# A change to a kernel

A Trainium2 kernel in raw Bass. Each change is traced through the code before it is run; then its result is given, and at the end why.

## The inputs

From the reference program:

~~~python
D_MODEL = 1024
BATCH = 1
SEQ = 512
DEPTH = 2
N_MIXERS = 2
N_NSA_LAYERS = (DEPTH + 1) // 2
N_HGRN_LAYERS = DEPTH // 2
NSA_HEADS = 16
NSA_KV_GROUPS = 4
NSA_GROUP_SIZE = NSA_HEADS // NSA_KV_GROUPS
NSA_HEAD_DIM = D_MODEL // NSA_HEADS
NSA_Q_DIM = NSA_HEADS * NSA_HEAD_DIM
NSA_KV_DIM = NSA_KV_GROUPS * NSA_HEAD_DIM
NSA_IN_DIM = NSA_Q_DIM + 6 * NSA_KV_DIM + 3 * NSA_HEADS
CMP_BLOCK = 32
CMP_STRIDE = 16
SEL_BLOCK = 64
N_SELECT = 8
WINDOW = 512
Q_BLOCK = 32
FORCED_SCORE = 1.0e4
REL_BUCKETS = 32
REL_MAX_DISTANCE = 1024
HGRN_EXPAND = 128
HGRN_HEADS = D_MODEL // HGRN_EXPAND
HGRN_KEY_DIM = HGRN_EXPAND
HGRN_VALUE_DIM = D_MODEL // HGRN_HEADS
HGRN_F_DIM = HGRN_HEADS * HGRN_KEY_DIM
HGRN_IN_DIM = 2 * HGRN_F_DIM + 2 * D_MODEL
HGRN_CHUNK = 32
MOE_GROUPS = 4
MOE_EXPERTS_PER_GROUP = 4
MOE_EXPERTS = MOE_GROUPS * MOE_EXPERTS_PER_GROUP
MOE_TOP_K = 2
MOE_FF = 512
MOE_ROW_BLOCK = 128
NORM_EPS = 1e-6
HEAD_DIM = 64
D_FF = 2752
A_HEADS = 6
A_WIDTH = 384
def setup_inputs(seed=0):
    out = dict(first_inputs(seed))
    for name, value in second_inputs(seed + 1).items():
        if name != "x":
            out[name + "_2"] = value
    return out
def setup_inputs(seed=0):
    import zlib
    import numpy as np
    out = dict(_drawn_inputs(seed))
    spreads = {}
    factors = {'norm_g': 3.33,
     'nsa_q_gain': 8.0,
     'nsa_k_gain': 8.0,
     'nsa_cmp_pe': 6.578,
     'hgrn_lower_bounds': 7.655,
     'hgrn_out_gain': 6.9,
     'ffn1_norm_2': 3.292,
     'rwkv_a0_2': 2.866,
     'rwkv_k_k_2': 8.0,
     'rwkv_k_a_2': 4.81,
     'rwkv_ln_w_2': 5.805,
     'rwkv_ln_b_2': 8.0,
     'rwkv_vres_mu_2': 44.427,
     'rwkv_v0_2': 67.989,
     'dsa_kv_norm_2': 8.0,
     'ffn2_norm_2': 4.671,
     'final_norm_2': 22.117}
    for name, (base, spread) in spreads.items():
        noise = np.random.default_rng([zlib.crc32(name.encode()), seed]).standard_normal(out[name].shape)
        drawn = base * np.exp(spread * noise) if base else spread * noise
        out[name] = jnp.asarray(drawn.astype(out[name].dtype))
    for name, factor in factors.items():
        out[name] = (out[name] * factor).astype(out[name].dtype)
    return out
~~~

## The kernel

This version passes the check below. Parts that the changes do not touch are left out, as marked.

~~~python
from contextlib import ExitStack
import numpy as np
import concourse.bass as bass
from concourse import mybir
ALU = mybir.AluOpType
ACT = mybir.ActivationFunctionType
F32 = mybir.dt.float32
F32R = mybir.dt.float32r
I32 = mybir.dt.int32
AX = mybir.AxisListType.X
NEG = -1.0e30
BUCKET_STARTS = [0, 1, 2, 3, 4, 5, 6, 7, 8, 9, 10, 11, 12, 13, 14, 15, 16, 21, 27, 35, 46, 59, 77,
# ... lines 13 to 15 left out
ARENA = 26212
AEND = ARENA - 2048
# ... lines 18 to 44 left out
    def mark(self, *key):
        self.n += self.step
        if key:
            self.table[key] = self.n
        return self.sem, self.step
    def also(self, *key):
        self.table[key] = self.n
    def at(self, *key):
        return self.sem, self.table[key] if self.final else 0
# ... lines 54 to 56 left out
    def wait_ge(self, sem, value):
        if value > self.known.get(id(sem), 0):
            self.known[id(sem)] = value
            self.e.wait_ge(sem, value)
    def chain(self):
        self.wait_ge(self.sem, self.n)
# ... lines 63 to 76 left out
    def take(self, key, *ends):
        i = self.n % len(self.bufs)
        self.n += 1
        self.place[key], self.before_it[key], self.ends[i] = i, self.ends[i], ends
        return self.bufs[i]
    def buf(self, key):
        return self.bufs[self.place.get(key, 0)]
    def before(self, key):
        return [signal.at(*event) for signal, *event in self.before_it[key]]
# ... lines 86 to 93 left out
def build(nc, T, out):
    ctx = ExitStack()
    with ctx:
# ... lines 97 to 107 left out
        hT, hTr = (x[:, :].rearrange("p (k t) -> p k t", k=8) for x in (hflat, hflat_r))
# ... lines 109 to 114 left out
        tiny = sb("tiny", [128, 64])
        condz = sb("condz", [128, 8, 32])[:, :, :]
        arena, arena_r = both("arena", ARENA)
# ... lines 118 to 137 left out
        def ring(bufs):
            rings.append(Ring(bufs))
            return rings[-1]
# ... lines 141 to 147 left out
            def take(self, key, *ends):
                return all_banks.take((self.stage, key), *ends)
            def buf(self, key):
                return all_banks.buf((self.stage, key))
            def before(self, key):
                return all_banks.before((self.stage, key))
        def edge(eng, name):
            eng.also("edge", name)
            for other in (pe, act, dve, pool):
                if ("edge", name) in other.table:
                    eng.wait_ge(*other.at("edge", name))
# ... lines 159 to 163 left out
            def f(self, *shape, of=arena):
                n = int(np.prod(shape))
                assert self.at + n <= self.end, (self.at, n, self.end)
                ap = of[:, self.at:self.at + n]
                self.at += n
                if len(shape) == 2:
                    ap = ap.rearrange("p (a b) -> p a b", a=shape[0])
                if len(shape) == 3:
                    ap = ap.rearrange("p (a b c) -> p a b c", a=shape[0], b=shape[1])
                return ap
        def sm(name, a=0, b=None):
            o, w = SOFF[name]
            return small[:, o + a:o + (w if b is None else b)]
        def cn(name):
            o, w = COFF[name]
            return const[:, o:o + w]
        ident, ones, blk = cn("ident"), cn("ones"), cn("blk")
        eps, geps, ceps = tiny[:, 0:1], tiny[:, 1:2], tiny[:, 2:3]
        cond, corners = tiny[:, 8:16], tiny[:, 52:53]
        rs_col, rs_root = tiny[:, 44:48], tiny[:, 48:52]
        rs_row = arena[:, ARENA - 512:ARENA]
        pairs = ring([(wbuf_r[:, i * 1024:i * 1024 + 512], wbuf_r[:, i * 1024 + 512:i * 1024 + 1024])
                      for i in range(4)])
        class Cuts:
            def __init__(self, name, jobs):
                self.name, self.jobs = name, jobs
                self.pieces = [(j, off, w) for j, job in enumerate(jobs) for off, w in job[2]]
                self.next = None
            def last_piece(self, j):
                return max(i for i, piece in enumerate(self.pieces) if piece[0] == j)
        def tiles_job(src, kt=8, n=4):
            return (src, n * kt * 128, [(j * kt * 128 + k * 128, min(4, kt - k) * 128) for j in range(n)
                                        for k in range(0, kt, 4)])
        def rows_job(src, width):
            return (src, 8 * width, [(k * width, width) for k in range(8)])
# ... lines 199 to 225 left out
        def cut_lo(v, c, i):
            c, i = cut_at(c, i)
            if c is None:
                return
            j, off, w = c.pieces[i]
            src, _ = slots.buf((c.name, "job", j))
            hi, lo = pairs.buf((c.name, i))
            dve.wait_ge(*act.at(c.name, "hi", i))
            v.tensor_tensor(lo[:, 0:w], src[:, off:off + w], hi[:, 0:w].bitcast(F32), ALU.subtract) \
                .then_inc(*dve.mark(c.name, "lo", i))
        def lin3_pe(p, c, ps, pieces, name, count, rh, rl, end, kt=8, ready=None, first=0):
# ... lines 237 to 282 left out
        def rms_act(a, name, ps, m, dst, bias=None, split=False):
# ... lines 284 to 298 left out
        def rms_dve(v, name, m, dst, gain, bias=None, lo=None):
# ... lines 300 to 356 left out
        def norm_col_pe(p, m, ps):
            n = m.name
            bank = ps.take((n, "col"), (act, n, "root"))
            for e in ps.before((n, "col")):
                pe.wait_ge(*e)
            pe.wait_ge(*pool.at(n, "sum", 7))
            for t4 in range(4):
                t = p.matmul(bank[:, t4:t4 + 1], m.acc[:, t4 * 128:t4 * 128 + 128], ones[:, 0:1], start=True, stop=True,
                             skip_group_check=True)
            t.then_inc(*pe.mark(n, "col"))
# ... lines 367 to 378 left out
        def norm_row_pe(p, m, ps):
            n = m.name
            bank = ps.take((n, "row"), (act, n, "row"))
            for e in ps.before((n, "row")):
                pe.wait_ge(*e)
            pe.wait_ge(*dve.at(n, "diag"))
            p.matmul(bank, ones, m.diag.rearrange("p a b -> p (a b)"), start=True, stop=True, skip_group_check=True) \
                .then_inc(*pe.mark(n, "row"))
# ... lines 387 to 390 left out
        def group_pe(p, key, ps, mat, sq):
            bank = ps.take((*key, "ssq"), (act, *key, "root"))
            for e in ps.before((*key, "ssq")):
                pe.wait_ge(*e)
            pe.wait_ge(*act.at(*key, "sq"))
            p.matmul(bank[:, 0:sq.shape[-1]], mat, sq, start=True, stop=True, skip_group_check=True) \
                .then_inc(*pe.mark(*key, "ssq"))
        def group_act(a, key, ps, src, sq, rs, n):
            a.activation(sq, src, ACT.Square).then_inc(*act.mark(*key, "sq"))
            act.wait_ge(*pe.at(*key, "ssq"))
            a.activation(rs, ps.buf((*key, "ssq"))[:, 0:sq.shape[-1]], ACT.Sqrt, scale=1.0 / n, bias=eps) \
                .then_inc(*act.mark(*key, "root"))
        def group_dve(v, key, dst, src, rs, gain):
            dve.wait_ge(*act.at(*key, "root"))
            v.reciprocal(rs, rs).then_inc(*dve.mark())
            dve.chain()
            if gain is None:
                v.tensor_tensor(dst, src, rs, ALU.mult).then_inc(*dve.mark(*key, "normed"))
# ... lines 409 to 420 stand in the diff
            for j, sl in slices:
                src, arrived = slots.buf(("ada", j, sl)) if (j, sl) in late else pre.slices[sl]
                w = src.rearrange("p (k c) -> p k c", k=8)
                bank = ps.take(("ada", j, sl), (act, "ada row", j, sl))
# ... lines 425 to 467 left out
        ar = Arena()
        Rb = ar.f(16, 512)
        pre.slices = [(arena[:, 4096 + i * SLOT:4096 + (i + 1) * SLOT], weights_in[NSLOT + i]) for i in range(4)]
        ar = Arena(20480)
        pre.sq, pre.rs, pre.tmp = [ar.f(512), ar.f(512)], ar.f(512), [ar.f(512), ar.f(512)]
# ... lines 473 to 475 left out
        pre.ps = Banks("pre")
        pre.cuts = None
        def pre_sp(s, cuts):
# ... lines 479 to 481 left out
            for j, sl in early:
                dst, arrived = pre.slices[sl]
# ... lines 484 to 567 left out
                v.tensor_copy(pre.rrow[0:16, hf * 320:hf * 320 + 320], pre.ps.buf(("row", hf))[0:16, 0:320]) \
                    .then_inc(*dve.mark("pre", "row", hf))
        nsa = Stage("nsa")
        ar = Arena()
        ar.at = 8192
# ... lines 573 to 580 left out
        mark = ar.at
# ... lines 582 to 585 left out
        nsa.raw = [[ar.f(512), ar.f(512)] for _ in range(2)]
        ar.at = mark
        nsa.b1, nsa.b2 = ar.f(2048), ar.f(2048)
        nsa.cuts = Cuts("nsa", [tiles_job(T["nsa"][i]) for i in range(4)]
                        + [tiles_job(T["nsa"][5][:, 0:1024], n=1), rows_job(T["nsa"][4], 512)])
        nsa.ps = Banks("nsa")
# ... lines 592 to 785 left out
        ar.at = mark
# ... lines 787 to 792 left out
        att.ps = banks(0, 1, 2, 3, 4, 5)
# ... lines 794 to 972 left out
        def res_act(a, m, norm=None):
# ... lines 974 to 983 left out
        def res_dve(v, m, gate, norm=None):
# ... lines 985 to 1191 left out
        def moe_act(a, m, norm=None, cuts=None):
# ... lines 1193 to 1260 left out
        def moe_dve(v, m, norm=None, cuts=None):
# ... lines 1262 to 1437 left out
        ar = Arena()
        hg.v, hg.sf, hg.kx, hg.q, hg.g = ar.f(4, 1024), ar.f(8, 512), ar.f(8, 512), ar.f(8, 512), ar.f(8, 512)
        hg.lb, hg.oml = ar.f(8), ar.f(8)
        mark = ar.at
        hg.t1, hg.t2 = ar.f(8), ar.f(8)
        ar.at = mark
        hg.St = [ar.f(128) for _ in range(3)]
        hg.el = ar.f(4)
        hg.cuts = Cuts("hgrn", [rows_job(T["hgrn"][i], 512) for i in range(2)]
                       + [tiles_job(T["hgrn"][2 + i]) for i in range(6)])
        hg.ps = Banks("hgrn")
        ar = Arena(4096, 8192)
# ... lines 1450 to 1452 left out
        ar = Arena(4096)
        hg.sq, hg.rs = [ar.f(512) for _ in range(3)], [ar.f(512) for _ in range(3)]
        cum = hT
        hgx = ring(hg.X)
        def by4(x):
            return x.rearrange("p (a b) -> p a b", a=4)
# ... lines 1459 to 1709 left out
        def hg_scan_act(a):
# ... lines 1711 to 1717 left out
            def root(h):
# ... lines 1719 to 1737 left out
        def ffn_plan(l, w, name, resid):
# ... lines 1739 to 1741 left out
            jobs = []
# ... lines 1743 to 1751 left out
        def ffn_pe(p, m):
            n, nm = m.name, m.norm
            pieces = iter(range(len(m.cuts.pieces)))
            def emptied(part):
                return lambda i: (dve, n, "up" if i % 2 else "gate", part, i // 2)
            def normed(k):
# ... lines 1758 to 1763 left out
            for part, kt in enumerate(m.kt):
                if part:
                    lin3_pe(p, m.cuts, m.ps, pieces, (n, "gu", part), 2 * kt, hTr, nm.lo, emptied(part))
                lin3_pe(p, m.cuts, m.ps, pieces, (n, "down", part), 8, m.gh, m.gl, lambda i: (dve, n, "down", part, i), kt,
                        ready=lambda k: dve.at(n, "g lo", part, k))
# ... lines 1769 to 1798 left out
        def ffn_dve(v, m, then):
# ... lines 1800 to 1818 left out
            for part, kt in enumerate(m.kt):
                for i in range(2 * kt):
# ... lines 1821 to 1826 left out
                    else:
                        dve.wait_ge(*act.at(m.norm.name, "row"))
# ... lines 1829 to 1840 left out
            if then is not fin.norm:
                norm_dve(v, then, 7)
        vfirst = arena[:, AEND:AEND + 1536].rearrange("p (a b) -> p a b", a=3)
        def mix_plan(l):
# ... lines 1845 to 1904 stand in the diff
            m.bh_flat, m.kh_flat = flat(m.bh), flat(m.kh)
            m.snap = [(m.bh_flat if i < 4 else m.kh_flat)[:, i % 4 * 384:i % 4 * 384 + 384] for i in range(8)]
            m.ps = Banks(m.name)
# ... lines 1908 to 1913 stand in the diff
                sp.wait_ge(*eng.at("edge", m.name + " shift"))
            s.dma_start(m.decay, T["ret"]).then_inc(*decay_in.mark(m.name))
            s.dma_start(m.rot, T["rot"]).then_inc(*decay_in.mark(m.name))
        def mix_proj_pe(p, m):
# ... lines 1918 to 1998 stand in the diff
                    .then_inc(*pool.mark(n, "log decay"))
        def ret_pe(p, m):
            n = m.name
            for z in range(4):
# ... lines 2003 to 2009 stand in the diff
                i, half, k = m.parts[u]
                w = 512 - 128 * k
                bank = m.ps6.take(("ret", u), (dve, n, "decayed", u))
# ... lines 2013 to 2019 stand in the diff
                h, w = 2 * i + half, 512 - 128 * k
                if half == 0 and k == 0:
                    m.hold.take(("ret", i), (act, n, "ret out", i))
                    for e in m.hold.before(("ret", i)):
                        pe.wait_ge(*e)
                o = m.hold.buf(("ret", i))
                pe.wait_ge(*dve.at(n, "decayed", u))
                p.matmul(o[half * 64:half * 64 + 64, k * 128:512], m.rv[:, k, h * 64:h * 64 + 64], m.sts[u % 4][:, 0:w],
                         start=k == 0, stop=k == 3, skip_group_check=True).then_inc(*pe.mark(n, "ret values", u))
                if half == 1 and k == 3:
                    group_pe(p, (n, "ret norm", i), m.ps6, blk, m.rsc[0])
            pipeline(16, scores, values)
        def ret_act(a, m):
            n = m.name
            for i in range(2):
                o = m.osave[:, 3 + i, :]
                act.wait_ge(*pe.at(n, "ret values", 8 * i + 7))
                a.activation(o, m.hold.buf(("ret", i)), ACT.Copy).then_inc(*act.mark(n, "ret out", i))
                act.chain()
                if i:
                    act.wait_ge(*dve.at(n, "ret norm", 0, "normed"))
                group_act(a, (n, "ret norm", i), m.ps6, o, *m.rsc, 64)
        def ret_dve(v, m):
# ... lines 2043 to 2052 stand in the diff
                v.tensor_tensor(t, m.ps6.buf(("rot", z)), sin, ALU.mult).then_inc(*dve.mark(n, "rot", z))
# ... lines 2054 to 2061 stand in the diff
                dve.wait_ge(*pe.at(n, "ret", u))
                if u > 3:
                    dve.wait_ge(*pe.at(n, "ret values", u - 4))
                v.tensor_tensor(m.sts[u % 4][:, 0:w], m.ps6.buf(("ret", u))[:, 0:w], m.decay[:, 2 * i + half, 0:w],
                                ALU.mult).then_inc(*dve.mark(n, "decayed", u))
            def close(u):
                i, half, k = m.parts[u]
                if half == 1 and k == 3:
                    o = m.osave[:, 3 + i, :]
                    group_dve(v, (n, "ret norm", i), o, o, m.rsc[1], None)
                    dve.chain()
# ... lines 2073 to 2081 stand in the diff
            pe.wait_ge(*dve.at(n, "c norm", "normed"))
# ... lines 2083 to 2130 stand in the diff
                        a.activation(dst[:, i, :], bank, ACT.Copy).then_inc(*act.mark(n, "lora", i, j))
# ... lines 2132 to 2171 stand in the diff
            def scores(u):
                h, qt = m.units[u]
                pr = slice((h % 2) * 64, (h % 2) * 64 + 64)
                if qt == 0:
# ... lines 2176 to 2178 left out
                    uk = sm("uk", 384 * l + 128 * (h // 2), 384 * l + 128 * (h // 2) + 128)
# ... lines 2180 to 2198 left out
            def values(u):
# ... lines 2200 to 2216 left out
                pr = slice((h % 2) * 64, (h % 2) * 64 + 64)
# ... lines 2218 to 2251 left out
        def dsa_dve(v, m):
# ... lines 2253 to 2265 left out
            def scale(u):
# ... lines 2267 to 2381 left out
                v.scalar_tensor_tensor(out=m.bon[:, i, :], in0=m.r[:, i, :], scalar=sm("rk", 3 * l + i, 3 * l + i + 1),
                                       in1=m.k[:, i, :], op0=ALU.mult, op1=ALU.mult).then_inc(*dve.mark(n, "rk"))
# ... lines 2384 to 2489 left out
        def head_dve(v, m, h):
            n = m.name
            Ab, Tn, X1, ak = m.sets[h % 3]
            TT = by4(m.TT[:, h, :])
# ... lines 2494 to 2664 left out
        fin.norm = Norm("fin norm", None, lambda k: dve.at("ffn11", "down", 2, k))
        fin.ps = Banks("fin")
# ... lines 2667 to 2691 left out
        mixes = [mix_plan(l) for l in range(2)]
# ... lines 2693 to 2713 left out
        def tensor_program(p):
# ... lines 2715 to 2722 left out
            moe_pe(p, moes[1])
            for l in range(2):
# ... lines 2725 to 2732 stand in the diff
                chunks_pe(p, m)
                res_pe(p, mix_res[l])
                ffn_pe(p, ffns[l][1])
            fin_pe(p)
        def scalar_program(a):
# ... lines 2738 to 2745 left out
            moe_act(a, moes[1], ffns[0][0].norm, ffns[0][0].cuts)
            for l in range(2):
# ... lines 2748 to 2755 stand in the diff
                chunks_act(a, m)
                res_act(a, mix_res[l], ffns[l][1].norm)
                ffn_act(a, ffns[l][1], afters[l][1])
            fin_act(a)
        def vector_program(v):
# ... lines 2761 to 2769 left out
            for l in range(2):
                ffn_dve(v, ffns[l][0], afters[l][0])
# ... lines 2772 to 2778 stand in the diff
                chunks_dve(v, m)
# ... lines 2780 to 2782 left out
        def pool_program(g):
            moe_pool(g, moes[0])
            moe_pool(g, moes[1])
# ... lines 2786 to 2792 stand in the diff
                    (pool_program, pool)]
# ... lines 2794 to 2842 left out
def constants():
# ... lines 2844 to 2873 left out
    ret = np.where(d[None] >= 0, np.exp(np.maximum(d, 0)[None] * lg[:, None, None]), 0.0).astype(f)
    rot = np.ascontiguousarray(np.stack([c["cos"], c["sin"]], axis=1))
    return rot, const, masks, onehot, np.ascontiguousarray(ret.transpose(1, 0, 2))
def lay_out(a):
    f = np.float32
    out = {}
    rot, const, masks, onehot, ret = constants()
# ... lines 2881 to 2905 left out
    m2 = _rows(a["moe_w2"]).reshape(32, 1, 128, 4096)
# ... lines 2907 to 2918 left out
    for l in range(2):
        w = a["w_in_2"][l]
        b, c = 1280, 2376
        ik = w[:, b + 1024:b + 1088]
# ... lines 2923 to 2926 left out
        wb = _rows(np.concatenate([w[:, c + 512:c + 768], w[:, b + 1088:b + 1096]], axis=1))
# ... lines 2928 to 2967 left out
    T = {k[3:]: nc.dram_tensor(k, v.shape, mybir.dt.from_np(v.dtype), kind="ExternalInput").ap()
         for k, v in arrays.items()}
# ... lines 2970 to 2974 left out
~~~

## The check

Each version is built for the chip and then run in the instruction-level simulator with its race detector on. The run must end, and the outputs must be finite and agree with the reference within bounds. A version can fail by a data race, a semaphore race, a deadlock, NaN or inf, wrong values, a read of memory that it has not written, or a refusal by the build. The simulator fills memory that was never written with NaN and refuses most reads of bytes that still belong to an earlier tile.

## Change 1, to the kernel above

~~~diff
--- before.py
+++ after.py
@@ -409,12 +409,6 @@
             else:
                 v.scalar_tensor_tensor(out=dst, in0=src, scalar=gain, in1=rs, op0=ALU.mult, op1=ALU.mult) \
                     .then_inc(*dve.mark(*key, "normed"))
-        def halves_dve(v, kz, i, *key):
-            dve.chain()
-            v.memset(kz[0:64, i + 1, :], 0.0).then_inc(*dve.mark())
-            v.tensor_copy(kz[64:128, i + 1, :], kz[64:128, i, :]).then_inc(*dve.mark())
-            dve.chain()
-            v.memset(kz[64:128, i, :], 0.0).then_inc(*dve.mark(*key))
         adas = [(j, sl) for j in range(4) for sl in range(6)]
         early, late = adas[0:4], adas[4:]
         def ada_pe(p, ps, slices):
@@ -1845,60 +1839,72 @@
             m = Stage(f"mix{l}")
             m.l = l
             m.nt = 26 if l else 25
-            m.cuts = Cuts(m.name, [tiles_job(T["win"][l * 8 + i]) for i in range(6)] + [
-                tiles_job(T["win"][l * 8 + 6][:, 0:1024 * (m.nt - 24)], n=m.nt - 24),
-                rows_job(T["win"][l * 8 + 7][:, 0:8 * 264], 264)])
+            jobs = [tiles_job(T["win"][l * 8 + i]) for i in range(6)]
+            tail = tiles_job(T["win"][l * 8 + 6][:, 0:1024 * (m.nt - 24)], n=m.nt - 24)
+            tok = rows_job(T["win"][l * 8 + 7][:, 0:8 * 264], 264)
+            m.cuts = Cuts(m.name, [jobs[3], jobs[4], tok, *jobs[0:3], jobs[5], tail])
+            m.order = [*range(12, 20), None, *range(12), *range(20, m.nt)]
+            m.upto = [0]
+            for i in m.order:
+                m.upto.append(m.upto[-1] + (8 if i is None else 2))
             m.norm = Norm(m.name + " norm", sm("mixn", 8 * l, 8 * l + 8), lambda k: dve.at(f"ffn{l}0", "down", 2, k))
             ar = Arena(0, AEND)
-            m.raw, m.rkvlo, m.mv = ar.f(10, 512), ar.f(10, 512), ar.f(512)
-            amark = ar.at
-            m.bq, m.cT = ar.f(3, 512), ar.f(512)
+            m.rkvlo = ar.f(10, 512)
+            m.raw = [ar.f(512) for _ in range(4)]
+            m.mv, m.bq, m.cT = ar.f(512), ar.f(3, 512), ar.f(512)
             imark = ar.at
-            m.iq, m.ik = ar.f(4, 512), ar.f(2, 512)
-            m.rq, m.rk, m.rg = ar.f(2, 512), ar.f(4, 512), ar.f(2, 512)
+            m.iq, m.ik = ar.f(4, 512), ar.f(512)
+            m.rq, m.rk, m.rg = ar.f(2, 512), ar.f(2, 512), ar.f(2, 512)
             m.rv, m.iw = ar.f(4, 256), ar.f(4, 8)
+            m.score = ar.f(4, 512)
             wmark = ar.at
+            m.work, m.rel, m.m8 = ar.f(512), [ar.f(512), ar.f(512)], ar.f(8)
+            m.csc = m.rel
+            m.omu = tiny[:, 53:64]
             m.osave = hT[:, 3:8, :]
-            m.dsts = [m.raw[:, i, :] for i in range(10)] + [m.bq[:, i, :] for i in range(3)] + [m.cT] + \
-                [m.iq[:, i, :] for i in range(4)] + [m.ik[:, 0, :]] + [m.rq[:, i, :] for i in range(2)] + \
-                [m.rk[:, 2 * i, :] for i in range(2)] + [m.rg[:, i, :] for i in range(2)]
-            m.m2 = hT[:, 0, :]
-            ar.at = wmark
+            m.dsts = [m.raw[i % 4] for i in range(10)] + [m.bq[:, i, :] for i in range(3)] + [m.cT] + \
+                [m.iq[:, i, :] for i in range(4)] + [m.ik] + [m.rq[:, i, :] for i in range(2)] + \
+                [m.rk[:, i, :] for i in range(2)] + [m.rg[:, i, :] for i in range(2)] + [m.raw[2]]
+            cost = [(qt + 1) * w for qt in range(1, 4) for w in 4 * [2] + 8 * [4]]
+            m.pace, credit = [], 0
+            for s in range(len(m.order)):
+                n, credit = 0, credit + 19 if s >= 8 else 0
+                while cost and credit >= cost[0]:
+                    credit -= cost.pop(0)
+                    n += 1
+                m.pace.append(n)
+            ar.at = imark
+            m.rot, m.tmp = ar.f(2, 512), [ar.f(512), ar.f(512)]
+            m.rsc = [ar.f(512)]
+            ar.at = AEND - 4096
+            m.lw, m.a, m.ak, m.spare = ar.f(3, 512), ar.f(3, 512), ar.f(512), ar.f(512)
+            m.rsc.append(m.spare)
+            m.ctok = by4(m.ak)
+            m.g, m.t0 = arena[:, 5120:6656].rearrange("p (a b) -> p a b", a=3), arena[:, 6656:7168]
             m.wb = wbuf[:, :].rearrange("p (a b) -> p a b", a=8)
             m.decay = m.wb[:, 0:4, :]
-            m.rot = ar.f(2, 512)
-            m.tmp = [ar.f(512) for _ in range(2)]
-            m.rsc = [ar.f(512), ar.f(512)]
             m.sts = [m.wb[:, 4 + i, :] for i in range(4)]
             m.parts = [(i, half, k) for i in range(2) for half in range(2) for k in range(4)]
-            ar.at = wmark
-            m.score, m.work = m.wb[:, 0:4, :], m.wb[:, 4, :]
-            m.ctok = by4(m.wb[:, 5, :])
-            m.m8 = ar.f(8)
-            m.rel = [m.wb[:, 6, :], m.wb[:, 7, :]]
-            m.csc = [ar.f(512), ar.f(512)]
             m.r, m.k, m.v, m.lo = m.rkvlo[:, 0:3, :], m.rkvlo[:, 3:6, :], m.rkvlo[:, 6:9, :], m.rkvlo[:, 9, :]
-            m.lw, m.a, m.g, m.t0 = m.raw[:, 0:3, :], m.raw[:, 3:6, :], m.raw[:, 6:9, :], m.raw[:, 9, :]
             ar.at = imark
+            m.PT = [ar.f(4, 512), ar.f(4, 512)]
             m.qls = [ar.f(512), ar.f(512)]
-            m.Pb = ring([ar.f(512) for _ in range(4)])
-            m.PT = [ar.f(4, 512), ar.f(4, 512)]
             m.olat = [ar.f(512), ar.f(512)]
+            m.Pb = ring([ar.f(512)] + [arena[:, wmark + i * 512:wmark + i * 512 + 512] for i in range(3)])
             m.st = [ar.f(8) for _ in range(4)]
             m.units = [(h, qt) for h in range(6) for qt in range(4)]
-            ar.at = amark
-            m.kkn, m.ah, m.bh, m.kh, m.rh = (ar.f(3, 512) for _ in range(5))
-            m.cum, m.bon = ar.f(3, 512), ar.f(3, 512)
-            m.sq3 = ar.f(3, 512)
+            ar.at = 7680
+            m.kkn, m.ah, m.bh, m.kh, m.rh, m.cum, m.sq3 = (ar.f(3, 512) for _ in range(7))
+            ar.at = wmark
+            m.bon = ar.f(3, 512)
             m.dec = tiny[:, 20:44].rearrange("p (a b) -> p a b", a=3)
             flat = lambda x: x.rearrange("p a b -> p (a b)")
             by_t = lambda x: flat(x).rearrange("p (a b) -> p a b", a=4)
             m.btok, m.ktok, m.vtok = by_t(m.cum), by_t(m.sq3), by_t(hT[:, 0:3, :])
-            m.ak, m.spare = ar.f(512), ar.f(512)
             m.TT = m.rkvlo[:, 0:6, :]
             m.W0 = by_t(m.v)
             m.sets = [(m.lo, m.mv, m.t0, m.ak)] + [tuple(m.wb[:, 4 * i + j, :] for j in range(4)) for i in range(2)]
-            m.Arb = [m.raw[:, i, :] for i in range(6)]
+            m.Arb = [(m.lw if i < 3 else m.a)[:, i % 3, :] for i in range(6)]
             m.y = m.kkn
             m.U = [x[:, 0:384] for x in (m.mv, m.t0, m.ak, m.spare)]
             m.Ws = m.lo[:, 0:384]
@@ -1908,6 +1914,16 @@
             m.ps6 = banks(0, 1, 2, 3, 4, 5)
             m.hold = banks(6, 7)
             return m
+        def mix_cuts(m, s):
+            if s >= len(m.order):
+                return (), ()
+            i, j = m.upto[s] + 3, m.upto[s + 1] + 3
+            return range(i, (i + j) // 2), range((i + j) // 2, j)
+        def mix_shifted(m, i):
+            l = m.l
+            if i == 25:
+                return slice(0, 16), m.raw[2], m.mv, m.omu[:, 10:11], sm("vmu")
+            return slice(0, 128), m.raw[i % 4], m.rkvlo[:, i, :], m.omu[:, i:i + 1], sm("mu", 10 * l + i, 10 * l + i + 1)
         def mix_proj_sp(s, m):
             fetch_jobs(s, m.cuts)
             for eng in (pe, act, dve):
@@ -1918,81 +1934,131 @@
             n, nm = m.name, m.norm
             pieces = iter(range(len(m.cuts.pieces)))
             def emptied(i):
-                return dve, n, "proj", i
-            lin3_pe(p, m.cuts, m.ps, pieces, (n, "proj"), 1, hTr, nm.lo, emptied, ready=lambda k: dve.at(nm.name, "lo", k))
-            norm_col_pe(p, nm, m.ps)
-            lin3_pe(p, m.cuts, m.ps, pieces, (n, "proj"), 1, hTr, nm.lo, emptied, first=1)
-            norm_row_pe(p, nm, m.ps)
-            lin3_pe(p, m.cuts, m.ps, pieces, (n, "proj"), m.nt - 2, hTr, nm.lo, emptied, first=2)
-            tok3_pe(p, m.cuts, m.ps, pieces, (n, "tok"), 264, hTr, nm.lo, lambda t4: (dve, n, "tok", t4))
+                return act if i in range(14, 18) else dve, n, "proj", i
+            side = index_pe(p, m)
+            for s, i in enumerate(m.order):
+                if i is None:
+                    tok3_pe(p, m.cuts, m.ps, pieces, (n, "tok"), 264, hTr, nm.lo, lambda t4: (dve, n, "tok", t4))
+                else:
+                    lin3_pe(p, m.cuts, m.ps, pieces, (n, "proj"), 1, hTr, nm.lo, emptied, first=i,
+                            ready=(lambda k: dve.at(nm.name, "lo", k)) if s == 0 else None)
+                if s == 0:
+                    norm_col_pe(p, nm, m.ps)
+                elif s == 1:
+                    norm_row_pe(p, nm, m.ps)
+                elif s == 4:
+                    group_pe(p, (n, "c norm"), m.ps, ones, m.csc[0])
+                for _ in range(m.pace[s]):
+                    next(side)
+            for _ in side:
+                pass
             edge(pe, n + " shift")
         def mix_proj_act(a, m):
             n, c = m.name, m.cuts
-            for i in range(m.nt):
-                cut_hi(a, c, 2 * i + 3)
-                cut_hi(a, c, 2 * i + 4)
-                if i == 0:
+            side = index_act(a, m)
+            for s in range(len(m.order) + 2):
+                first, second = mix_cuts(m, s)
+                for i in first:
+                    cut_hi(a, c, i)
+                if 0 < s <= len(m.order):
+                    i = m.order[s - 1]
+                    if i is None:
+                        for t4 in range(4):
+                            act.wait_ge(*pe.at(n, "tok"))
+                            a.activation(m.rv[:, t4, :], m.ps.buf((n, "tok", t4))[:, 0:256], ACT.Identity,
+                                         scale=rs_col[:, t4:t4 + 1]).then_inc(*act.mark(n, "tok", t4))
+                    elif 14 <= i < 18:
+                        act.wait_ge(*pe.at(n, "proj", i))
+                        a.activation(m.dsts[i], m.ps.buf((n, "proj", i)), ACT.Copy).then_inc(*act.mark(n, "proj", i))
+                    for _ in range(m.pace[s - 1]):
+                        next(side)
+                if s == 4:
+                    act.wait_ge(*dve.at(n, "proj", 13))
+                    a.activation(m.csc[0], m.cT, ACT.Square).then_inc(*act.mark(n, "c norm", "sq"))
+                elif s == 6:
+                    act.wait_ge(*pe.at(n, "c norm", "ssq"))
+                    a.activation(m.csc[1], m.ps.buf((n, "c norm", "ssq")), ACT.Sqrt, scale=1.0 / 128, bias=eps) \
+                        .then_inc(*act.mark(n, "c norm", "root"))
+                for i in second:
+                    cut_hi(a, c, i)
+                if s == 0:
                     norm_col_act(a, m.norm, m.ps)
-                elif i == 1:
+                elif s == 1:
                     norm_row_act(a, m.norm, m.ps)
-                elif i in (23, 24):
-                    act.wait_ge(*dve.at(n, "proj", i))
-                    a.activation(m.dsts[i], m.dsts[i], ACT.Silu).then_inc(*act.mark(n, "silu", i))
-            for i in range(8):
-                cut_hi(a, c, 2 * m.nt + i + 3)
-            for t4 in range(4):
-                act.wait_ge(*pe.at(n, "tok"))
-                a.activation(m.rv[:, t4, :], m.ps.buf((n, "tok", t4))[:, 0:256], ACT.Identity, scale=rs_col[:, t4:t4 + 1]) \
-                    .then_inc(*act.mark(n, "tok", t4))
+                else:
+                    i = m.order[s - 2]
+                    if i in (23, 24):
+                        act.wait_ge(*dve.at(n, "proj", i))
+                        a.activation(m.dsts[i], m.dsts[i], ACT.Silu).then_inc(*act.mark(n, "silu", i))
+                    elif i is not None and i not in range(10, 25):
+                        rows, x, o, keep, _ = mix_shifted(m, i)
+                        act.wait_ge(*dve.at(n, "proj", i))
+                        act.wait_ge(*dve.at(n, "kept"))
+                        a.activation(o[rows], x[rows], ACT.Identity, scale=keep[rows]).then_inc(*act.mark(n, "kept", i))
+            for _ in side:
+                pass
             edge(act, n + " shift")
         def mix_proj_dve(v, m):
             n, c = m.name, m.cuts
+            side = index_dve(v, m)
             def scaled(i):
+                if i is None:
+                    for t4 in range(4):
+                        dve.wait_ge(*act.at(n, "tok", t4))
+                        col = rs_col[:, t4:t4 + 1]
+                        v.tensor_scalar(m.iw[:, t4, :], m.ps.buf((n, "tok", t4))[:, 256:264], col, col, ALU.mult,
+                                        ALU.mult).then_inc(*dve.mark(n, "tok", t4))
+                    return
+                if 14 <= i < 18:
+                    return
                 bank = m.ps.buf((n, "proj", i))
                 dve.wait_ge(*pe.at(n, "proj", i))
+                if 4 <= i < 10:
+                    dve.wait_ge(*dve.at(n, "shifted", i - 4))
                 if i == 25:
-                    v.tensor_tensor(m.mv[0:16, :], bank[0:16, :], rs_row[0:16, :], ALU.mult).then_inc(*dve.mark(n, "proj", i))
+                    dve.wait_ge(*dve.at(n, "shifted", 9))
+                    v.tensor_tensor(m.dsts[i][0:16, :], bank[0:16, :], rs_row[0:16, :], ALU.mult) \
+                        .then_inc(*dve.mark(n, "proj", i))
                 elif i in (21, 22):
                     v.scalar_tensor_tensor(out=m.dsts[i], in0=bank, scalar=0.125, in1=rs_row, op0=ALU.mult, op1=ALU.mult) \
                         .then_inc(*dve.mark(n, "proj", i))
                 else:
                     v.tensor_tensor(m.dsts[i], bank, rs_row, ALU.mult).then_inc(*dve.mark(n, "proj", i))
-            for i in range(m.nt):
-                cut_lo(v, c, 2 * i + 3)
-                cut_lo(v, c, 2 * i + 4)
-                if i == 0:
+            def shifted(i):
+                if i is None or i in range(10, 25):
+                    return
+                rows, x, o, _, taken = mix_shifted(m, i)
+                dve.wait_ge(*act.at(n, "kept", i))
+                v.scalar_tensor_tensor(out=o[rows, 1:512], in0=x[rows, 0:511], scalar=taken[rows], in1=o[rows, 1:512],
+                                       op0=ALU.mult, op1=ALU.add).then_inc(*dve.mark(n, "shifted", i))
+            for s in range(len(m.order) + 3):
+                first, second = mix_cuts(m, s)
+                for i in first:
+                    cut_lo(v, c, i)
+                if s == 2:
+                    dve.wait_ge(*act.at(m.norm.name, "row"))
+                    scaled(m.order[0])
+                if 2 <= s <= len(m.order):
+                    scaled(m.order[s - 1])
+                if s >= 3:
+                    shifted(m.order[s - 3])
+                if 0 < s <= len(m.order):
+                    for _ in range(m.pace[s - 1]):
+                        next(side)
+                for i in second:
+                    cut_lo(v, c, i)
+                if s == 0:
                     norm_col_dve(v, m.norm)
-                else:
-                    if i == 1:
-                        dve.wait_ge(*act.at(m.norm.name, "row"))
-                        scaled(0)
-                    scaled(i)
-            for i in range(8):
-                cut_lo(v, c, 2 * m.nt + i + 3)
-            for t4 in range(4):
-                dve.wait_ge(*act.at(n, "tok", t4))
-                v.tensor_scalar(m.iw[:, t4, :], m.ps.buf((n, "tok", t4))[:, 256:264], rs_col[:, t4:t4 + 1], 8 ** -0.5,
-                                ALU.mult, ALU.mult).then_inc(*dve.mark(n, "tok", t4))
+                    v.tensor_scalar(m.omu[:, 0:10], sm("mu", 10 * m.l, 10 * m.l + 10), -1.0, 1.0, ALU.mult, ALU.add) \
+                        .then_inc(*dve.mark())
+                    v.tensor_scalar(m.omu[:, 10:11], sm("vmu"), -1.0, 1.0, ALU.mult, ALU.add).then_inc(*dve.mark(n, "kept"))
+                elif s == 7:
+                    group_dve(v, (n, "c norm"), m.cT, m.cT, m.csc[1], sm("kvn", m.l, m.l + 1))
             edge(dve, n + " shift")
-            if m.l:
-                v.tensor_tensor(m.m2[0:16, 1:512], m.mv[0:16, 0:511], m.mv[0:16, 1:512], ALU.subtract).then_inc(*dve.mark())
-                v.tensor_scalar(m.m2[0:16, 0:1], m.mv[0:16, 0:1], -1.0, None, ALU.mult).then_inc(*dve.mark())
-                dve.chain()
-                v.scalar_tensor_tensor(out=m.mv[0:16, :], in0=m.m2[0:16, :], scalar=sm("vmu")[0:16], in1=m.mv[0:16, :],
-                                       op0=ALU.mult, op1=ALU.add).then_inc(*dve.mark())
-        def mix_shift_pool(g, m):
-            n, l = m.name, m.l
-            edge(pool, n + " shift")
-            for i in range(10):
-                o, x = m.rkvlo[:, i, :], m.raw[:, i, :]
-                g.tensor_tensor(o[:, 1:512], x[:, 0:511], x[:, 1:512], ALU.subtract).then_inc(*pool.mark())
-                g.tensor_scalar(o[:, 0:1], x[:, 0:1], -1.0, None, ALU.mult).then_inc(*pool.mark())
-                pool.chain()
-                g.tensor_scalar(o, o, sm("mu", 10 * l + i, 10 * l + i + 1), None, ALU.mult).then_inc(*pool.mark())
-                pool.chain()
-                g.tensor_tensor(o, o, x, ALU.add).then_inc(*pool.mark())
-            pool.also(n, "shifted")
-            edge(pool, n + " index")
+            for _ in side:
+                pass
+        def mix_decay_pool(g, m):
+            n = m.name
             pool.wait_ge(*act.at(n, "lora", 2, 2))
             for i in range(3):
                 g.tensor_scalar(m.lw[:, i, :], m.lw[:, i, :], -float(np.exp(-0.5)), None, ALU.mult) \
@@ -2003,7 +2069,7 @@
                 bank = m.ps6.take(("rot", z), (dve, n, "rot", z))
                 for e in m.ps6.before(("rot", z)):
                     pe.wait_ge(*e)
-                src = m.rq[:, z, :] if z < 2 else m.rk[:, 2 * (z - 2), :]
+                src = m.rq[:, z, :] if z < 2 else m.rk[:, z - 2, :]
                 p.matmul(bank, cn("perm"), src, start=True, stop=True, skip_group_check=True) \
                     .then_inc(*pe.mark(n, "rot", z))
             def scores(u):
@@ -2013,7 +2079,8 @@
                 for e in m.ps6.before(("ret", u)):
                     pe.wait_ge(*e)
                 pe.wait_ge(*dve.at(n, "rotated"))
-                p.matmul(bank[:, 0:w], m.rk[:, 2 * i + half, k * 128:k * 128 + 128], m.rq[:, i, k * 128:512], start=True,
+                pr = slice(half * 64, half * 64 + 64)
+                p.matmul(bank[:, 0:w], m.rk[pr, i, k * 128:k * 128 + 128], m.rq[pr, i, k * 128:512], start=True,
                          stop=True, skip_group_check=True).then_inc(*pe.mark(n, "ret", u))
             def values(u):
                 i, half, k = m.parts[u]
@@ -2043,10 +2110,8 @@
             n = m.name
             dve.wait_ge(*decay_in.at(n))
             cos, sin = m.rot[:, 0, :], m.rot[:, 1, :]
-            dve.chain()
-            halves_dve(v, m.ik, 0)
             for z in range(4):
-                x = m.rq[:, z, :] if z < 2 else m.rk[:, 2 * (z - 2), :]
+                x = m.rq[:, z, :] if z < 2 else m.rk[:, z - 2, :]
                 t = m.tmp[z % 2]
                 dve.wait_ge(*pe.at(n, "rot", z))
                 dve.chain()
@@ -2054,8 +2119,6 @@
                 v.tensor_tensor(x, x, cos, ALU.mult).then_inc(*dve.mark())
                 dve.chain()
                 v.tensor_tensor(x, x, t, ALU.add).then_inc(*dve.mark(n, "rotated"))
-                if z > 1:
-                    halves_dve(v, m.rk, 2 * (z - 2), n, "rotated")
             def decayed(u):
                 i, half, k = m.parts[u]
                 w = 512 - 128 * k
@@ -2073,9 +2136,80 @@
                     v.tensor_tensor(o, o, m.rg[:, i, :], ALU.mult).then_inc(*dve.mark())
             pipeline(16, decayed, close)
         def index_pe(p, m):
+            n = m.name
+            for qt in range(1, 4):
+                w = (qt + 1) * 128
+                for pair in range(4):
+                    for h in (2 * pair, 2 * pair + 1):
+                        pr = slice(h % 2 * 64, h % 2 * 64 + 64)
+                        bank = m.ps.take(("index", qt, h), (act, n, "relu", qt, h))
+                        for e in m.ps.before(("index", qt, h)):
+                            pe.wait_ge(*e)
+                        pe.wait_ge(*dve.at(n, "proj", 18))
+                        pe.wait_ge(*act.at(n, "proj", 14 + pair))
+                        p.matmul(bank[:, 0:w], m.iq[pr, pair, qt * 128:qt * 128 + 128], m.ik[pr, 0:w], start=True,
+                                 stop=True, skip_group_check=True).then_inc(*pe.mark(n, "index", qt, h))
+                    yield
+                for _ in range(8):
+                    yield
+        def index_act(a, m):
+            n = m.name
+            u = 0
+            for qt in range(1, 4):
+                w = (qt + 1) * 128
+                for h in range(8):
+                    act.wait_ge(*pe.at(n, "index", qt, h))
+                    if u > 1:
+                        act.wait_ge(*dve.at(n, "weighed", *last[u % 2]))
+                    elif u == 0:
+                        last = [None, None]
+                        act.wait_ge(*dve.at(n, "c norm", "normed"))
+                    a.activation(m.rel[u % 2][:, 0:w], m.ps.buf(("index", qt, h))[:, 0:w], ACT.Relu,
+                                 scale=0.125 * 8 ** -0.5).then_inc(*act.mark(n, "relu", qt, h))
+                    last[u % 2] = (qt, h)
+                    u += 1
+                    if h % 2:
+                        yield
+                for _ in range(8):
+                    yield
+        def index_dve(v, m):
+            n = m.name
+            for qt in range(1, 4):
+                w = (qt + 1) * 128
+                sc, work = m.score[:, qt, 0:w], m.work[:, 0:w]
+                for h in range(8):
+                    x = m.rel[h % 2][:, 0:w]
+                    dve.wait_ge(*act.at(n, "relu", qt, h))
+                    if h == 0:
+                        dve.wait_ge(*dve.at(n, "tok", qt))
+                        v.tensor_scalar(sc, x, m.iw[:, qt, h:h + 1], None, ALU.mult).then_inc(*dve.mark(n, "weighed", qt, h))
+                    else:
+                        dve.chain()
+                        v.scalar_tensor_tensor(out=sc, in0=x, scalar=m.iw[:, qt, h:h + 1], in1=sc, op0=ALU.mult,
+                                               op1=ALU.add).then_inc(*dve.mark(n, "weighed", qt, h))
+                    if h % 2:
+                        yield
+                for it in range(16):
+                    if it == 0:
+                        dve.chain()
+                        v.tensor_tensor(m.score[:, qt, qt * 128:w], m.score[:, qt, qt * 128:w], cn("cb"), ALU.add) \
+                            .then_inc(*dve.mark())
+                        dve.chain()
+                        v.tensor_copy(work, sc).then_inc(*dve.mark())
+                    dve.chain()
+                    v.max(m.m8, work).then_inc(*dve.mark())
+                    dve.chain()
+                    v.match_replace(work, m.m8, work, -3.3e38).then_inc(*dve.mark())
+                    if it == 15:
+                        dve.chain()
+                        v.tensor_tensor(sc, work, sc, ALU.is_equal).then_inc(*dve.mark())
+                        dve.chain()
+                        v.tensor_scalar(sc, sc, NEG, None, ALU.mult).then_inc(*dve.mark())
+                    if it % 2:
+                        yield
+            v.tensor_scalar(m.score[:, 0, 0:128], cn("cb"), -1.0e38, NEG, ALU.is_lt, ALU.mult).then_inc(*dve.mark())
+        def lora_pe(p, m):
             n, l = m.name, m.l
-            edge(pe, n + " index")
-            group_pe(p, (n, "c norm"), m.ps, ones, m.csc[0])
             bank = m.ps.take("ctok", (act, n, "ctok"))
             for e in m.ps.before("ctok"):
                 pe.wait_ge(*e)
@@ -2083,48 +2217,25 @@
             for t4 in range(4):
                 t = p.transpose(bank[:, t4 * 128:t4 * 128 + 128], m.cT[:, t4 * 128:t4 * 128 + 128], ident)
             t.then_inc(*pe.mark(n, "ctok"))
-            for qt in range(4):
-                w = (qt + 1) * 128
-                for h in range(8):
-                    bank = m.ps.take(("index", qt, h), (act, n, "relu", qt, h))
-                    for e in m.ps.before(("index", qt, h)):
-                        pe.wait_ge(*e)
-                    p.matmul(bank[:, 0:w], m.iq[:, h // 2, qt * 128:qt * 128 + 128], m.ik[:, h % 2, 0:w], start=True,
-                             stop=True, skip_group_check=True).then_inc(*pe.mark(n, "index", qt, h))
             lora = sm("lora", 384 * l, 384 * l + 384)
-            for i in range(3):
-                cs = slice(i * 128, i * 128 + 128)
-                for j, rows in enumerate((slice(0, 32), slice(32, 64), slice(64, 128))):
+            for j, rows in ((1, slice(32, 64)), (0, slice(0, 32)), (2, slice(64, 128))):
+                for i in range(3):
+                    cs = slice(i * 128, i * 128 + 128)
                     bank = m.ps.take(("lora", i, j), (act, n, "lora", i, j))
                     for e in m.ps.before(("lora", i, j)):
                         pe.wait_ge(*e)
-                    pe.wait_ge(*pool.at(n, "shifted"))
-                    if j == 0:
-                        pe.wait_ge(*act.at(n, "lo tanh"))
-                    elif j == 2:
-                        pe.wait_ge(*act.at(n, "lo sigmoid"))
+                    if j != 1:
+                        pe.wait_ge(*act.at(n, "lo", j))
                     p.matmul(bank, lora[rows, cs], m.lo[rows, :], start=True, stop=True, skip_group_check=True) \
                         .then_inc(*pe.mark(n, "lora", i, j))
-        def index_act(a, m):
+        def lora_act(a, m):
             n, l = m.name, m.l
-            edge(act, n + " index")
-            group_act(a, (n, "c norm"), m.ps, m.cT, *m.csc, 128)
+            a.activation(m.lo[0:32, :], m.lo[0:32, :], ACT.Tanh).then_inc(*act.mark(n, "lo", 0))
+            a.activation(m.lo[64:128, :], m.lo[64:128, :], ACT.Sigmoid).then_inc(*act.mark(n, "lo", 2))
             act.wait_ge(*pe.at(n, "ctok"))
             a.activation(m.ctok, by4(m.ps.buf("ctok")), ACT.Copy).then_inc(*act.mark(n, "ctok"))
-            for qt in range(4):
-                w = (qt + 1) * 128
-                for h in range(8):
-                    act.wait_ge(*pe.at(n, "index", qt, h))
-                    u = qt * 8 + h
-                    if u > 1:
-                        act.wait_ge(*dve.at(n, "weighed", *divmod(u - 2, 8)))
-                    a.activation(m.rel[u % 2][:, 0:w], m.ps.buf(("index", qt, h))[:, 0:w], ACT.Relu, scale=0.125) \
-                        .then_inc(*act.mark(n, "relu", qt, h))
-            act.wait_ge(*pool.at(n, "shifted"))
-            a.activation(m.lo[0:32, :], m.lo[0:32, :], ACT.Tanh).then_inc(*act.mark(n, "lo tanh"))
-            a.activation(m.lo[64:128, :], m.lo[64:128, :], ACT.Sigmoid).then_inc(*act.mark(n, "lo sigmoid"))
-            for i in range(3):
-                for j, dst in enumerate((m.lw, m.a, m.g)):
+            for j, dst in ((1, m.a), (0, m.lw), (2, m.g)):
+                for i in range(3):
                     bank = m.ps.buf(("lora", i, j))
                     act.wait_ge(*pe.at(n, "lora", i, j))
                     if j == 2:
@@ -2132,40 +2243,6 @@
                     else:
                         a.activation(dst[:, i, :], bank, ACT.Sigmoid,
                                      bias=sm(("w0", "a0")[j], 3 * l + i, 3 * l + i + 1)).then_inc(*act.mark(n, "lora", i, j))
-        def index_dve(v, m):
-            n, l = m.name, m.l
-            edge(dve, n + " index")
-            group_dve(v, (n, "c norm"), m.cT, m.cT, m.csc[1], sm("kvn", l, l + 1))
-            for qt in range(4):
-                w = (qt + 1) * 128
-                sc = m.score[:, qt, 0:w]
-                for h in range(8):
-                    x = m.rel[h % 2][:, 0:w]
-                    dve.wait_ge(*act.at(n, "relu", qt, h))
-                    if h == 0:
-                        v.tensor_scalar(sc, x, m.iw[:, qt, h:h + 1], None, ALU.mult).then_inc(*dve.mark(n, "weighed", qt, h))
-                    else:
-                        dve.chain()
-                        v.scalar_tensor_tensor(out=sc, in0=x, scalar=m.iw[:, qt, h:h + 1], in1=sc, op0=ALU.mult,
-                                               op1=ALU.add).then_inc(*dve.mark(n, "weighed", qt, h))
-                dve.chain()
-                v.tensor_tensor(m.score[:, qt, qt * 128:w], m.score[:, qt, qt * 128:w], cn("cb"), ALU.add) \
-                    .then_inc(*dve.mark())
-                dve.chain()
-                if qt == 0:
-                    v.tensor_scalar(m.score[:, 0, 0:128], cn("cb"), -1.0e38, NEG, ALU.is_lt, ALU.mult).then_inc(*dve.mark())
-                    continue
-                work = m.work[:, 0:w]
-                v.tensor_copy(work, sc).then_inc(*dve.mark())
-                for it in range(16):
-                    dve.chain()
-                    v.max(m.m8, work).then_inc(*dve.mark())
-                    dve.chain()
-                    v.match_replace(work, m.m8, work, -3.3e38).then_inc(*dve.mark())
-                dve.chain()
-                v.tensor_tensor(sc, work, sc, ALU.is_equal).then_inc(*dve.mark())
-                dve.chain()
-                v.tensor_scalar(sc, sc, NEG, None, ALU.mult).then_inc(*dve.mark())
         def dsa_pe(p, m):
             n, l, ps = m.name, m.l, m.ps6
             edge(pe, n + " dsa")
@@ -2725,8 +2802,8 @@
                 ffn_pe(p, ffns[l][0])
                 m = mixes[l]
                 mix_proj_pe(p, m)
+                lora_pe(p, m)
                 ret_pe(p, m)
-                index_pe(p, m)
                 dsa_pe(p, m)
                 rwkv_in_pe(p, m)
                 in_turn(head_pe, p, m)
@@ -2748,8 +2825,8 @@
                 ffn_act(a, ffns[l][0], afters[l][0])
                 m = mixes[l]
                 mix_proj_act(a, m)
+                lora_act(a, m)
                 ret_act(a, m)
-                index_act(a, m)
                 dsa_act(a, m)
                 rwkv_in_act(a, m)
                 in_turn(head_act, a, m)
@@ -2772,7 +2849,6 @@
                 m = mixes[l]
                 mix_proj_dve(v, m)
                 ret_dve(v, m)
-                index_dve(v, m)
                 dsa_dve(v, m)
                 rwkv_in_dve(v, m)
                 in_turn(head_dve, v, m)
@@ -2786,7 +2862,7 @@
             norm_pool(g, ffns[0][0].norm)
             for l in range(2):
                 norm_pool(g, mixes[l].norm)
-                mix_shift_pool(g, mixes[l])
+                mix_decay_pool(g, mixes[l])
                 norm_pool(g, ffns[l][1].norm)
                 norm_pool(g, afters[l][1])
         programs = [(sync_program, sp), (tensor_program, pe), (scalar_program, act), (vector_program, dve),
~~~

### Trace

1. The diff, hunk by hunk.
 - `halves_dve` is deleted (zero-padded halves of `m.ik`, `m.rk`).
 - `mix_plan`: jobs reordered; `m.order`, `m.upto`, `m.pace` added; the arena relaid; `m.raw` shrinks to 4 buffers, `m.ik` to 1, `m.rk` to 2; `m.omu = tiny[:, 53:64]` is new.
 - `mix_cuts` and `mix_shifted` are new.
 - `mix_proj_pe/act/dve`: new order, tok in ninth place, index generators interleaved, token shift moved from Pool to ACT and DVE.
 - `mix_shift_pool` becomes `mix_decay_pool`.
 - `ret_pe`, `ret_dve`: partition slices replace zero padding.
 - `index_*` become generators; `lora_pe`, `lora_act` split off; the "index" edge goes.
 - The programs call the new functions.

2. Layout, in fp32 columns. `rkvlo` 0–5120, `raw` 5120–7168, `mv` to 7680, `bq` to 9216, `cT` to 9728 (`imark`). `iq` to 11776, `ik` to 12288, `rq` to 13312, `rk` to 14336, `rg` to 15360, `rv` to 16384, `iw` to 16416, `score` to 18464 (`wmark`), `work` to 18976, `rel` to 20000, `m8` to 20008. AEND is 26212 − 2048 = 24164, so `ar.at = AEND - 4096` is 20068: `lw` to 21604, `a` to 23140, `ak` to 23652, `spare` to 24164. The assert `self.at + n <= self.end` holds with equality. In the attention overlay `PT` ends at 13824, `qls` 14848, `olat` 15872, `Pb[0]` 16384, and the four `st` at 16416, exactly where `score` begins. From 7680 seven triples end at 18432; `bon` is 18464–20000. No build refusal over space.

3. Does the job order match `m.order`? Jobs are tiles 12–15, 16–19, tok, 0–11, 20–23, tail. The order is `[*range(12, 20), None, *range(12), *range(20, m.nt)]`. Tile pieces number 2 and tok 8, as `m.upto` counts. `dsts` has 10+3+1+4+1+2+2+2 = 25 entries, then `m.raw[2]` as index 25. Matched.

4. Cutting lead. `mix_cuts(m, s)` gives upto[s]+3 to upto[s+1]+3. At s=0: piece 3, then 4. At s=8 (tok): 19–22, then 23–26. At s=9: 27, then 28. The ring has four pairs, so piece 27 needs piece 23 consumed, the last of tok, issued before the index matmuls of PE step 8. Piece 28 needs piece 24, in PE step 9. PE step 9 follows the index matmuls, and its bank needs a relu; ACT does the relus before its second cut. No cycle here. Each later step has the same form.

5. Pace. `credit + 19 if s >= 8 else 0` parses as a conditional over the whole sum. Costs: qt 1: 4×4 + 8×8 = 80; qt 2: 24 + 96 = 120; qt 3: 32 + 128 = 160; total 360 over 36 items. Layer 0 has 26 steps, 18 of them crediting: 342. After 80+120+32 = 232, 110 remains, so six of the eight last items run and two are left. Layer 1 has 19 crediting steps: 361, all 36 items. Each generator yields 4+8 per qt, 36 in all, so no `next(side)` runs off the end.

6. Suspicion: the DVE calls `edge(dve, n + " shift")` before `for _ in side: pass`, while PE and ACT exhaust their generators first. Can DVE wait for relus that wait for its own later "weighed"? By step 5 the leftovers in layer 0 are two top-k items and the qt-0 mask, and in layer 1 only the qt-0 mask. All weighings are before the edge, so the PE and ACT edges are reachable. Closed by the count 342 ≥ 232.

7. Index start. PE step 8 waits `dve.at(n, "proj", 18)` and `act.at(n, "proj", 14 + pair)`. Tile 18 is order index 6, scaled in DVE step 7; tiles 14–17 are indices 2–5, copied in ACT steps 3–6. Relu u=0 waits `(n, "c norm", "normed")`, DVE step 7; that protects `csc`, which is `rel`. PE's read of `csc[0]` is covered by ACT's step-6 wait on "ssq". Relu u waits for the weighing of u−2 through `last`; DVE uses `h % 2`, the same parity since each qt has 8 heads. `iw` for qt is waited for by `dve.at(n, "tok", qt)`.

8. Index banks: `emptied` names ACT for 14–17, since the conditional binds before the comma; ACT alone reads those. Tok banks end with DVE's tok, which waits for ACT's. Index banks end with relu.

9. Values: `iq` is now raw, lacking the query's rs. `iw` is multiplied by `col` twice and relu carries `0.125 * 8 ** -0.5`. As rs is positive, relu(rs·x)·rs·w equals the old product. `ik` still gets `rs_row`. The deleted helper copied `kz[64:128, i]` to the odd buffer, so tile 18 had both halves filled; `m.ik[pr]` picks the same keys. `ret` uses `rk[pr, i]` with `rq[pr, i]`, dropping only zero products. Both operands start on partition 0 or 64, legal row positions.

10. Shift: ACT writes (1−mu)·x, DVE adds mu·x[t−1] on columns 1–511; column 0 keeps (1−mu)x. The old form was x + mu(x[t−1]−x[t]), with −x at column 0. Equal. `omu` is written in DVE step 0, and ACT waits for "kept". `omu` has 11 columns, 53–63 of 64; printed names end at `corners`, 52:53. Whether omitted code uses 53–63 is not printed.

11. `raw` reuse: scaled(i), i=4..9, runs in DVE step i+10; shifted(i−4) in step i+8, so the self-wait is on an earlier instruction. That shift waited for ACT's "kept", so ACT's read is done as well. i=25: scaled in step 27, shifted(9) in step 21. Final trips: DVE s = len+2 handles the last shift, ACT s = len+1 its kept. All tiles served.

12. Could `lo` of the norm overlap 20068–24164? Its allocation is left out. Projection-time buffers end at 20008, and the region from 20068 is first written by ACT after its edge, which follows all PE projections. Harmless either way.

13. After the edge. `lora_act` writes `g` over `raw[0..2]`; ACT's edge waits for DVE's, after every shift. Leftover top-k uses `work`, `m8`, `score`: disjoint from `lw`, `a`, `ak`. The DMA of `rot` lands on `iq` and decay on `wbuf`; SP waits for all three edges, PE's after its last index matmul. `tmp` and `rsc[0]` overlie `iq`/`ik`, also after PE's edge. `rg`'s Silu is before ACT's edge, which DVE awaits.

14. Pool: its wait is `act.at(n, "lora", 2, 2)`; in the new order j=1,0,2 this is still the last. `lo` is read for j=1 on rows 32–64, disjoint from the tanh and sigmoid rows; j=0,2 wait for `("lo", j)`.

15. Later overlays (`Pb` over `rel`, `sq3` over `score`, `ak` over `ctok`) depend on the "dsa" edge and the start of the RWKV stage, mostly left out. `edge(pe, n + " dsa")` is printed; the same kind of overlay (`kkn` on `bq`) existed before.

16. Weighing: no fault is established. The riskiest new access is the interleaved relu write to `rel`, closed by `act.wait_ge(*dve.at(n, "weighed", *last[u % 2]))`, together with the DVE edge before its generator's end, closed by the pace count. What remains is unseen overlays. The forecast is a pass.

Verdict before the run: it passes the check (chance of passing: 78 in 100).

### Result

The version failed with a data race.

~~~text
PsumBankConflict: PSUM bank conflict (core 0): Activation READ(ps2) and the earlier PE WRITE(ps2) both use PSUM bank 2, partitions 0-31, and nothing orders them: the earlier instruction is PE instruction #9793 and engine Activation is only synchronized with PE instructions through #9783.
Prior Instruction I-13392 :  PE Matmult out=[dt.float32@ps2_set:[[512, 128], [1, 512]]] in=[dt.float32@arena_set+13312:[[26212, 128], [1, 512]], dt.float32@const_set+384:[[1156, 128], [1, 128]]] start_tensor_calc=True stop_tensor_calc=True tile_size=(128, 128) tile_position=(0, 0)  update:S[pe_done]++1
Current Instruction I-26104 : ACT Activation wait:S[pe_done]>=1611 out=[dt.float32@arena_set+22116:[[26212, 128], [1, 512]]] in=[dt.float32@ps2_set:[[512, 128], [1, 512]], dt.float32@small_set+881:[[3609, 128], [1, 1]], 1, 0] func=ActivationFunctionType.Sigmoid  update:S[act_done]++1
~~~

## Trying a fix

The message sets an ACT Sigmoid reading ps2 against an earlier PE matmul writing it. Output column 22116 is `m.a[:, 1, :]` (`m.a` starts at 21604), so ACT is reading lora (1, 1). The PE input at 13312 is `m.rk[:, 0, :]` with `cn("perm")`: rot z = 2, which takes the third bank of `m.ps6`. Lora takes its banks from `m.ps`, over `all_banks`. These rings keep separate `before` lists but share physical banks. Formerly the "shift" edge stood between projection and `ret_pe`; the change put `lora_pe(p, m)` after that edge, so rot overwrites unread lora banks. PE has to wait for ACT's last lora read. Its count covers ctok and all nine lora reads, banks 6 and 7 of `m.hold` included. The return to `m.ps6` in `dsa_pe` has its own edge.

~~~diff
--- before.py
+++ after.py
@@ -2066,4 +2066,5 @@
         def ret_pe(p, m):
             n = m.name
+            pe.wait_ge(*act.at(n, "lora", 2, 2))
             for z in range(4):
                 bank = m.ps6.take(("rot", z), (dve, n, "rot", z))
~~~

ACT marks lora (2, 2) after every other lora read and the ctok copy, so no rot, score or value matmul can reach a bank still in use. The earlier banks are covered by the "shift" edge. The wait depends only on work issued before `ret_pe`, so it closes no cycle. What remains is a second fault hidden behind this one, chiefly in the overlays of the later stages or in `tiny` columns 53 to 63, whose other uses are not printed. Chance of passing: 84 in 100.

The patched version passed the check.

The run confirms that the one wait ends the reported conflict and that no other fault in the check stands behind it; the patched version was not run on a chip. It cures the fault. The wait is coarser than one per bank: rot 0 also waits for the last lora read, so the first rot matmuls can no longer overlap the later lora reads. The change otherwise stays whole, and the printed code shows no other place to mend. The try calls `dsa_pe` a return to `m.ps6`, but since the change it follows `ret_pe`, which already draws from that ring, so no switch back to it stands there.

## Why change 1 failed

`take` and `before` know only their own ring's occupants, so a switch between rings over the same PSUM needs an order of its own. Before the change, lora came after `ret_pe` in PE's program, the "index" edge stood at that switch of ring, and the "dsa" edge stood at the switch back to `m.ps6`. A chip can be harmed: an early overwrite loses lora values, and the Trainium skill's PSUM page says overlapping accesses by two engines to one bank and quadrant raise `PSUM_COLLISION`.

The trace in hindsight. No step visited the handover from `lora_pe` to `ret_pe`. Step 1 noted that "the 'index' edge goes", but no later step listed what that edge had ordered. Step 8 closed banks only inside `m.ps`, with "Index banks end with relu". Step 13, "After the edge", checked SBUF overlays alone, and step 14 looked only at the lora waits.

The printed code was enough: `before` reads `before_it` of one ring, `m.ps6.before(("rot", z))` is the only bank wait before the rot matmuls, and the new program order is `mix_proj_pe`, `lora_pe`, `ret_pe`. Step 16's "What remains is unseen overlays" was therefore false. The recounts of steps 2, 3, 5 and 11 hold.

To carry over. When a change reorders stages or drops an edge, and neighbouring stages draw PSUM banks from different rings, list each switch of ring and find the wait that orders the next writer after the last reader of each shared bank.
